# A change to a kernel

A Trainium2 kernel in Tile. Each change is traced through the code before it is run; then its result is given, and at the end why.

## The inputs

From the reference program:

~~~python
D_MODEL = 1024
BATCH = 1
SEQ = 1024
DEPTH = 1
D_CONV = D_MODEL
CONV_WIDTH = 3
HEAD_DIM = 64
HEADS_PER_GROUP = 8
DILATED_GROUPS = ((128, 1), (512, 4), (2048, 16))
N_ATTN_HEADS = HEADS_PER_GROUP * len(DILATED_GROUPS)
D_ATTN = N_ATTN_HEADS * HEAD_DIM
D_ATTN_OUT = HEADS_PER_GROUP * HEAD_DIM
BLOCK = 128
ROT_DIM = HEAD_DIM // 4
ROPE_THETA = 500000.0
PEER_HEADS = 8
PEER_N_KEYS = 128
PEER_N_EXPERTS = PEER_N_KEYS * PEER_N_KEYS
PEER_TOPK = 16
PEER_D_HALF = 128
PEER_D_QUERY = 2 * PEER_D_HALF
PEER_CHUNK = 128
RMS_EPS = 1e-6
kernel_name = "hybrid_gatedconv_dilatedattn_peer"
_drawn_inputs = setup_inputs
def setup_inputs(seed: int = 0) -> dict:
    key = jax.random.key(seed)
    ks = jax.random.split(key, 16)
    f32 = jnp.float32
    d_in = 3 * D_CONV + 3 * D_ATTN + 2 * D_MODEL
    x = jax.random.normal(ks[0], (BATCH, SEQ, D_MODEL), f32)
    offset = jax.random.randint(ks[1], (BATCH, 1), 0, 1024, dtype=jnp.int32)
    positions = (offset + jnp.arange(SEQ, dtype=jnp.int32)[None, :]).astype(jnp.int32)
    norm_mix = 1.0 + 0.01 * jax.random.normal(ks[2], (DEPTH, D_MODEL), f32)
    w_in = jax.random.normal(ks[3], (DEPTH, D_MODEL, d_in), f32) * D_MODEL ** -0.5
    conv_w = jax.random.normal(ks[4], (DEPTH, CONV_WIDTH, D_CONV), f32) * CONV_WIDTH ** -0.5
    w_conv_out = jax.random.normal(ks[5], (DEPTH, D_CONV, D_MODEL), f32) * D_CONV ** -0.5
    w_attn_out = jax.random.normal(ks[6], (DEPTH, D_ATTN_OUT, D_MODEL), f32) * D_ATTN_OUT ** -0.5
    gate_bias = 0.01 * jax.random.normal(ks[7], (DEPTH, 2, D_MODEL), f32)
    w_out = jax.random.normal(ks[8], (DEPTH, D_MODEL, D_MODEL), f32) * D_MODEL ** -0.5
    norm_ffn = 1.0 + 0.01 * jax.random.normal(ks[9], (DEPTH, D_MODEL), f32)
    peer_w_query = jax.random.normal(ks[10], (DEPTH, D_MODEL, PEER_HEADS * PEER_D_QUERY), f32) * D_MODEL ** -0.5
    peer_sub_keys = jax.random.normal(ks[11], (DEPTH, PEER_HEADS, 2, PEER_N_KEYS, PEER_D_HALF), f32) * PEER_D_HALF ** -0.5
    peer_down = jax.random.normal(ks[12], (DEPTH, PEER_N_EXPERTS, D_MODEL), f32) * D_MODEL ** -0.5
    peer_up = jax.random.normal(ks[13], (DEPTH, PEER_N_EXPERTS, D_MODEL), f32) * PEER_HEADS ** -0.5
    final_norm = 1.0 + 0.01 * jax.random.normal(ks[14], (D_MODEL,), f32)
    return {"x": x, "positions": positions, "norm_mix": norm_mix, "w_in": w_in,
            "conv_w": conv_w, "w_conv_out": w_conv_out, "w_attn_out": w_attn_out,
            "gate_bias": gate_bias, "w_out": w_out, "norm_ffn": norm_ffn,
            "peer_w_query": peer_w_query, "peer_sub_keys": peer_sub_keys,
            "peer_down": peer_down, "peer_up": peer_up, "final_norm": final_norm}
def setup_inputs(seed=0):
    import zlib
    import numpy as np
    out = dict(_drawn_inputs(seed))
    spreads = {}
    factors = {'norm_mix': 8.796,
     'gate_bias': 24.18,
     'norm_ffn': 200.0,
     'final_norm': 188.709,
     'w_attn_out': 4.257}
    for name, (base, spread) in spreads.items():
        noise = np.random.default_rng([zlib.crc32(name.encode()), seed]).standard_normal(out[name].shape)
        drawn = base * np.exp(spread * noise) if base else spread * noise
        out[name] = __import__('jax').numpy.asarray(drawn.astype(out[name].dtype))
    for name, factor in factors.items():
        out[name] = (out[name] * factor).astype(out[name].dtype)
    return out
~~~

## The kernel

This version passes the check below. Parts that the changes do not touch are left out, as marked.

~~~python
from contextlib import ExitStack
import concourse.bass as bass
import concourse.tile as tile
from concourse import mybir
from concourse.masks import make_identity
from concourse._compat import with_exitstack
F32 = mybir.dt.float32
F32R = mybir.dt.float32r
I32 = mybir.dt.int32
U32 = mybir.dt.uint32
AF = mybir.ActivationFunctionType
ALU = mybir.AluOpType
AX = mybir.AxisListType
PSUM = bass.MemoryType.PSUM
P = 128
T = 1024
TH = 512
D = 1024
KD = D // P
EPS = 1e-6
NEG = -1.0e30
LOW = -3.0e38
TWO_PI_1 = 6.28125
TWO_PI_2 = 1.935307179586476925286767e-3
MAGIC = 12582912.0
BIGS = 12
ROWS = 4
TC = 32
NB = 4
PACE_B = 2.6
PACE_D = 1.95
AHEAD = 3
LO_B = 0
LO_D = 2
GATES = 4
UPS = 7
HELD = 6
KVB = 1
FILL = ((0, 0, 0, 0), (1, 1, 1, 1), (1, 1, 1, 1))
@with_exitstack
def hybrid_layer(ctx, tc, x, xT, pos, rotc, norm_mix, w_proj, w_v, conv_w, w_conv_out, w_attn_out,
                 gate_bias, w_out, norm_ffn, w_query, sub_keys, down, down_t, up, final_norm, out):
    nc = tc.nc
    V, S, G, PE = nc.vector, nc.scalar, nc.gpsimd, nc.tensor
    const = ctx.enter_context(tc.tile_pool(name="const", bufs=1))
    m8 = ctx.enter_context(tc.tile_pool(name="m8", bufs=BIGS))
    wp = ctx.enter_context(tc.tile_pool(name="wp", bufs=2))
    gt = ctx.enter_context(tc.tile_pool(name="gt", bufs=ROWS))
    ex = ctx.enter_context(tc.tile_pool(name="ex", bufs=1))
    pj = ctx.enter_context(tc.tile_pool(name="pj", bufs=4, space=PSUM))
    psc = ctx.enter_context(tc.tile_pool(name="psc", bufs=2, space=PSUM))
    ppt = ctx.enter_context(tc.tile_pool(name="ppt", bufs=1, space=PSUM))
    ppv = ctx.enter_context(tc.tile_pool(name="ppv", bufs=1, space=PSUM))
    dram = ctx.enter_context(tc.tile_pool(name="dram", bufs=1, space=bass.MemoryType.DRAM))
    mix = ExitStack()
    w2k = mix.enter_context(tc.tile_pool(name="w2k", bufs=2))
    sm = mix.enter_context(tc.tile_pool(name="sm", bufs=2))
    def big(name):
        return m8.tile([P, 4, TH], F32, tag="big", name=name)
    def bigr(name):
        return m8.tile([P, 4, TH], F32R, tag="big", name=name)
    ident = const.tile([P, P], F32, name="ident")
    make_identity(nc, ident)
    ones = const.tile([P, P], F32, name="ones")
    V.memset(ones, 1.0)
    diff = w2k.tile([P, P], F32, tag="t0", name="diff")
    G.iota(diff, pattern=[[1, P]], base=0, channel_multiplier=-1, allow_small_or_imprecise_dtypes=True)
    band = const.tile([P, 2, P], F32, name="band")
    V.tensor_scalar(band[:, 0], diff, 0.0, NEG, op0=ALU.is_lt, op1=ALU.mult)
    V.tensor_scalar(band[:, 1], diff, 0.0, NEG, op0=ALU.is_gt, op1=ALU.mult)
    di = w2k.tile([P, P], I32, tag="t1", name="di")
    G.iota(di, pattern=[[1, P]], base=P, channel_multiplier=-1)
    V.tensor_scalar(di, di, 3, None, op0=ALU.bitwise_and)
    V.tensor_copy(diff, di)
    comb = const.tile([P, 2, P], F32, name="comb")
    V.tensor_scalar(comb[:, 0], diff, 0.0, NEG, op0=ALU.not_equal, op1=ALU.mult)
    V.tensor_tensor(comb[:, 1], comb[:, 0], band[:, 1], op=ALU.min)
    io16 = const.tile([P, 16], F32, name="io16")
    G.iota(io16, pattern=[[1, 16]], base=0, channel_multiplier=0, allow_small_or_imprecise_dtypes=True)
    sel = const.tile([P, 4, P], F32, name="sel")
    G.iota(sel, pattern=[[-2, 4], [-1, 2], [0, 64]], base=0, channel_multiplier=1,
           allow_small_or_imprecise_dtypes=True)
    V.tensor_scalar(sel, sel, 0.0, None, op0=ALU.is_equal)
    rc = const.tile([P, 2], F32, name="rc")
    nc.sync.dma_start(rc, rotc)
    nmix = const.tile([P, KD], F32, name="nmix")
    nc.sync.dma_start(nmix, norm_mix)
    cw = const.tile([P, KD, 3], F32, name="cw")
    nc.sync.dma_start(cw, conv_w)
    gb = const.tile([P, 2, KD], F32, name="gb")
    nc.sync.dma_start(gb, gate_bias)
    halfpi = const.tile([P, 1], F32, name="halfpi")
    V.memset(halfpi, 1.5707963267948966)
    carry = const.tile([P, KD, 2], F32, name="carry")
    V.memset(carry, 0.0)
    iota = const.tile([P, P], F32, name="iota")
    G.iota(iota, pattern=[[1, P]], base=0, channel_multiplier=0, allow_small_or_imprecise_dtypes=True)
    kprev = sm.tile([P, 4, P], F32, bufs=1, name="kprev")
    vprev = sm.tile([P, TH], F32, bufs=1, name="vprev")
    qpad = [sm.tile([P, 2, TH], F32, tag=f"qpad{j}", bufs=1, name=f"qpad{j}") for j in range(2)]
# ... lines 101 to 103 left out
    kv_d = dram.tile([2, 2, P, 4, TH], F32, name="kv_d")
    h1_d = dram.tile([T, D], F32, name="h1_d")
    u2_d = dram.tile([T, D], F32, name="u2_d")
    y_d = dram.tile([2, KD, P, TH], F32, name="y_d")
    g_d = dram.tile([TH // TC, P, P, TC], F32, name="g_d")
    def row_scale(src):
        g = wp.tile([P, D], F32, tag="raw", name="grow")
        nc.sync.dma_start(g, src.to_broadcast([P, D]))
        return g
    wcount = [0]
    def weights(src, n=8, lo_dve=0):
        raw = wp.tile([P, n, D // n], F32, tag="raw", name="raw")
        nc.sync.dma_start(raw, src)
        hi = wp.tile([P, n, D // n], F32R, tag="hi", name="hi")
        S.copy(hi, raw)
        lo = wp.tile([P, n, D // n], F32R, tag="lo", name="lo")
        wcount[0] += 1
        e = V if lo_dve and wcount[0] % lo_dve == 0 else G
        e.tensor_tensor(lo, raw, hi.bitcast(F32), op=ALU.subtract)
        return hi, lo
    def mm3(ps, l, r, first, last):
        PE.matmul(ps, l[0], r[0], start=first, stop=False)
        PE.matmul(ps, l[0], r[1], start=False, stop=False)
        PE.matmul(ps, l[1], r[0], start=False, stop=last)
    def split(hi, lo, src, eng=None):
        S.copy(hi, src)
        (eng or V).tensor_tensor(lo, src, hi.bitcast(F32), op=ALU.subtract)
    def project(w, act, nk=KD):
        ps = pj.tile([P, TH], F32, tag="pj", name="ps")
        for k in range(nk):
            mm3(ps, (w[0][:, k], w[1][:, k]), (act[0][k // 4][:, k % 4], act[1][k // 4][:, k % 4]),
                k == 0, k == nk - 1)
        return ps
    def rstd_of(y, ss, t1):
        V.tensor_scalar(ss, ss, 1.0 / D, EPS, op0=ALU.mult, op1=ALU.add)
        S.sqrt(t1, ss)
        V.reciprocal(y, t1)
        V.tensor_tensor(t1, y, y, op=ALU.mult)
        V.tensor_tensor(t1, t1, ss, op=ALU.mult)
        V.tensor_scalar(t1, t1, -0.5, 1.5, op0=ALU.mult, op1=ALU.add)
        V.tensor_tensor(y, y, t1, op=ALU.mult)
    def tokrow(tiles, tt):
        return tiles[tt // 2].rearrange("p a b -> p (a b)")[:, (tt % 2) * D:(tt % 2) * D + D]
    result = {}
    def natural(t, g):
        if g == 0:
            return t
        return t.rearrange("p (r i) -> p i r", r=4)
    def token_order(t, g):
        if g == 0:
            return t
        return t.rearrange("p (i r) -> p i r", r=4)
    def prologue(half):
        t0 = half * TH
        xh = [big("xh0"), big("xh1")]
        for a in range(2):
            nc.sync.dma_start(xh[a], xT[:, 4 * a:4 * a + 4, t0:t0 + TH])
        pss = pj.tile([P, TH], F32, tag="pj", name="pss")
        for k in range(KD):
            sq = w2k.tile([P, TH], F32, tag="t0", name="sq")
            S.activation(sq, xh[k // 4][:, k % 4], AF.Square)
            PE.matmul(pss, ones, sq, start=(k == 0), stop=(k == KD - 1))
        rs = w2k.tile([P, TH], F32, tag="Sn", bufs=1, name="rs")
        t1 = w2k.tile([P, TH], F32, tag="t1", name="t1")
        ss = w2k.tile([P, TH], F32, tag="t2", bufs=1, name="ss")
        V.tensor_copy(ss, pss)
        rstd_of(rs, ss, t1)
        uhi, ulo = [bigr("uhi0"), bigr("uhi1")], [bigr("ulo0"), bigr("ulo1")]
        for k in range(KD):
            u = w2k.tile([P, TH], F32, tag="t0", name="u")
            V.scalar_tensor_tensor(u, xh[k // 4][:, k % 4], nmix[:, k:k + 1], rs, op0=ALU.mult, op1=ALU.mult)
            split(uhi[k // 4][:, k % 4], ulo[k // 4][:, k % 4], u)
        U = (uhi, ulo)
        pi = w2k.tile([P, TH], I32, tag="t1", name="pi")
        nc.sync.dma_start(pi, pos[:, t0:t0 + TH].to_broadcast([P, TH]))
        ang = w2k.tile([P, TH], F32, tag="t2", bufs=1, name="ang")
        V.tensor_copy(ang, pi)
        V.tensor_scalar(ang, ang, rc[:, 0:1], None, op0=ALU.mult)
        nn = w2k.tile([P, TH], F32, tag="t1", name="nn")
        V.tensor_scalar(nn, ang, 0.15915494309189535, MAGIC, op0=ALU.mult, op1=ALU.add)
        V.tensor_scalar(nn, nn, MAGIC, None, op0=ALU.subtract)
        V.scalar_tensor_tensor(ang, nn, -TWO_PI_1, ang, op0=ALU.mult, op1=ALU.add)
        V.scalar_tensor_tensor(ang, nn, -TWO_PI_2, ang, op0=ALU.mult, op1=ALU.add)
        V.tensor_scalar(ang, ang, 3.1415925, -3.1415925, op0=ALU.min, op1=ALU.max)
        Sn = w2k.tile([P, TH], F32, tag="Sn", bufs=1, name="Sn")
        S.activation(Sn, ang, AF.Sin)
        V.tensor_scalar(Sn, Sn, rc[:, 1:2], None, op0=ALU.mult)
        ab = w2k.tile([P, TH], F32, tag="t1", name="ab")
        S.activation(ab, ang, AF.Abs)
        Cn = w2k.tile([P, TH], F32, tag="Cn", bufs=1, name="Cn")
        S.activation(Cn, ab, AF.Sin, bias=halfpi, scale=-1.0)
        swap = list(range(8, 16)) + list(range(8)) + list(range(16, 32))
        def rotate(dst, ps, g):
            raw = w2k.tile([P, TH], F32, tag="t0", name="rraw")
            S.copy(raw, ps)
            sw = w2k.tile([P, TH], F32, tag="t1", name="sw")
            V.stream_shuffle(sw, raw, swap)
            G.tensor_tensor(sw, sw, Sn, op=ALU.mult)
            V.tensor_tensor(raw, raw, Cn, op=ALU.mult)
            for r, d in dst:
                V.tensor_tensor(natural(d, g), token_order(raw[r], g), token_order(sw[r], g), op=ALU.add)
        result["in", half] = (U, rotate)
    def mixer(half):
# ... lines 207 to 209 left out
        lo_dve = LO_B if half else 0
        fill = list(range(KD))
        def conv(c):
            pc = project(weights(w_proj[8 + c], lo_dve=lo_dve), U)
            cg = w2k.tile([P, TH], F32, tag="t0", name="cg")
            S.copy(cg, pc)
            px = project(weights(w_proj[16 + c], lo_dve=lo_dve), U)
            xc = w2k.tile([P, TH], F32, tag="t1", name="xc")
            S.copy(xc, px)
            z = w2k.tile([P, TH + 2], F32, tag="t2", bufs=1, name="z")
# ... lines 220 to 222 left out
            cv = w2k.tile([P, TH], F32, tag="t0", name="cv")
# ... lines 224 to 228 left out
            bg = w2k.tile([P, TH], F32, tag="t1", name="bg")
# ... lines 230 to 233 left out
        N = []
        stats = []
        for g in range(3):
# ... lines 237 to 241 left out
            pv4 = [pj.tile([P, TH], F32, tag="pj", name=f"pv{b}") for b in range(4)]
            for k2 in range(4):
                w = weights(w_v[g, k2], 2, lo_dve=lo_dve)
                for kk in range(2):
                    k = 2 * k2 + kk
                    for b in range(4):
                        def tok(u):
                            a = u[k // 4][:, k % 4]
                            if g == 0:
                                return a[:, b * P:b * P + P]
                            return a.rearrange("p (i r) -> p r i", r=4)[:, b]
# ... lines 253 to 258 left out
            nm = sm.tile([P, 4, 8], F32, tag=f"nm{g}", bufs=1, name="nm")
            ll = sm.tile([P, 4, 8], F32, tag=f"ll{g}", bufs=1, name="ll")
            stats.append((nm, ll))
            mask = comb if g == 2 else band
            for hp in range(4):
# ... lines 264 to 267 left out
                if half == 1 and g > 0:
                    kp = sm.tile([P, TH], F32, tag="kp", bufs=KVB, name="kp")
                    vp = sm.tile([P, 4, P], F32, tag="vp", bufs=KVB, name="vp")
                    nc.sync.dma_start(kp, kv_d[g - 1, 0, :, hp])
                    nc.sync.dma_start(vp, kv_d[g - 1, 1, :, :, hp * P:hp * P + P])
                pv = ppv.tile([P, 4, P], F32, tag="pv", name="pv")
                for b2, e in ((0, 0), (0, 1), (2, 0), (2, 1)):
# ... lines 275 to 285 left out
                    sc = psc.tile([P, 2, 2, P], F32, tag="sc", name="sc")
                    pm = w2k.tile([P, 2, 2, P], F32, tag="x0", name="pm")
                    mx = sm.tile([P, 2], F32, tag="mx", bufs=3, name="mx")
                    pt = ppt.tile([P, 2, 2, P], F32, tag="pt", name="pt")
                    pts = w2k.tile([P, 2, 2, P], F32, tag="x1", name="pts")
# ... lines 291 to 329 left out
        for g in range(3):
            pair = []
            for j in range(2):
                ps = psc.tile([P, TH], F32, tag="sc", name="pst")
# ... lines 334 to 343 left out
        V.tensor_tensor(low, rws[0][0], rws[1][0], op=ALU.min)
        V.tensor_tensor(low, low, rws[2][0], op=ALU.min)
        den = rbuf[1][:8, 3]
# ... lines 347 to 359 left out
        for hp in range(4):
            acc = w2k.tile([P, TH], F32, tag="t0", name="oacc")
            for g in range(3):
                pb = psc.tile([P, TH], F32, tag="sc", name="pb")
# ... lines 364 to 366 left out
                else:
                    tt = w2k.tile([P, TH], F32, tag="t1", name="ott")
# ... lines 369 to 380 left out
        Y = (yhi, ylo)
        O = ([ohi], [olo])
        mg = [big("mg0"), big("mg1")]
        for c in range(KD):
            sg = []
            for j in range(2):
                pg = project(weights(w_proj[48 + 8 * j + c], lo_dve=lo_dve), U)
                s1 = w2k.tile([P, TH], F32, tag="t0" if j == 0 else "t1", name="s1")
# ... lines 389 to 392 left out
            ys = w2k.tile([P, TH], F32, tag="x0", name="ys")
            S.copy(ys, py)
            V.tensor_tensor(dst, sg[0], ys, op=ALU.mult)
            raw = wp.tile([P, 4, P], F32, tag="raw", name="rawa")
            nc.sync.dma_start(raw, w_attn_out[c])
            hi = wp.tile([P, 4, P], F32R, tag="hi", name="hia")
            lo = wp.tile([P, 4, P], F32R, tag="lo", name="loa")
            split(hi, lo, raw, G)
            pa = project((hi, lo), O, 4)
            ya = w2k.tile([P, TH], F32, tag="x1", name="ya")
            S.copy(ya, pa)
            V.tensor_tensor(sg[1], sg[1], ya, op=ALU.mult)
            V.tensor_tensor(dst, dst, sg[1], op=ALU.add)
            yield 18.4
        mhi, mlo = [bigr("mhi0"), bigr("mhi1")], [bigr("mlo0"), bigr("mlo1")]
        for k in range(KD):
            split(mhi[k // 4][:, k % 4], mlo[k // 4][:, k % 4], mg[k // 4][:, k % 4])
        h1 = [big("h10"), big("h11")]
        for tt in range(4):
            nc.sync.dma_start(tokrow(h1, tt), x[t0 + tt * P:t0 + tt * P + P])
        for n in range(2):
            po = [pj.tile([P, TH], F32, tag="pj", name=f"po{tt}") for tt in range(4)]
            for k2 in range(4):
                w = weights(w_out[n, k2], 2, lo_dve=lo_dve)
                for kk in range(2):
                    k = 2 * k2 + kk
                    for tt in range(4):
                        ts = slice(tt * P, tt * P + P)
                        mm3(po[tt], (mhi[k // 4][:, k % 4, ts], mlo[k // 4][:, k % 4, ts]),
                            (w[0][:, kk], w[1][:, kk]), k == 0, k == KD - 1)
                yield 5.3
            for tt in range(4):
                d = tokrow(h1, tt)[:, n * TH:n * TH + TH]
                V.tensor_tensor(d, d, po[tt], op=ALU.add)
        u2 = [big("u20"), big("u21")]
        nffn = row_scale(norm_ffn)
        for tt in range(4):
            hrow, urow = tokrow(h1, tt), tokrow(u2, tt)
            st = sm.tile([P, 3], F32, tag="st", name="st")
            S.activation(urow, hrow, AF.Square, accum_out=st[:, 0:1])
            rstd_of(st[:, 1:2], st[:, 0:1], st[:, 2:3])
            V.scalar_tensor_tensor(urow, hrow, st[:, 1:2], nffn, op0=ALU.mult, op1=ALU.mult)
            if half == 0:
                nc.sync.dma_start(h1_d[t0 + tt * P:t0 + tt * P + P], hrow)
                nc.sync.dma_start(u2_d[t0 + tt * P:t0 + tt * P + P], urow)
        vhi, vlo = [bigr("vhi0"), bigr("vhi1")], [bigr("vlo0"), bigr("vlo1")]
        for k in range(KD):
            ps = pj.tile([P, TH], F32, tag="pj", name="pst2")
            for tt in range(4):
                PE.transpose(ps[:, tt * P:tt * P + P], tokrow(u2, tt)[:, k * P:k * P + P], ident)
            split(vhi[k // 4][:, k % 4], vlo[k // 4][:, k % 4], ps)
        U2 = (vhi, vlo)
        yield 4.0
        if half == 0:
            prologue(1)
        s_t = [m8.tile([P, 16, P], F32, tag="big", name=f"s_t{tt}") for tt in range(4)]
        for hc in range(16):
            if hc % 4 == 0:
                sk = w2k.tile([P, 4, P], F32, tag="x0", name="sk")
                nc.sync.dma_start(sk, sub_keys[hc // 4])
            pq = project(weights(w_query[hc], lo_dve=lo_dve), U2)
            qt = w2k.tile([P, TH], F32, tag="x1", name="qt")
            S.copy(qt, pq)
            pk = psc.tile([P, 4, P], F32, tag="sc", name="pk")
            for tt in range(4):
                PE.matmul(pk[:, tt], qt[:, tt * P:tt * P + P], sk[:, hc % 4], start=True, stop=True)
            for tt in range(4):
                S.copy(s_t[tt][:, hc], pk[:, tt])
            yield 6.2
        result[half] = (s_t, h1, U2)
    def choose(s_t, last):
        tv = ex.tile([P, 16, 16], F32, tag="tv", name="tv")
        ti = ex.tile([P, 16, 16], U32, tag="ti", name="ti")
        for hc in range(16):
            sv = s_t[:, hc]
            V.max(tv[:, hc, 0:8], sv)
            V.max_index(ti[:, hc, 0:8], tv[:, hc, 0:8], sv)
            V.match_replace(sv, tv[:, hc, 0:8], sv, LOW)
            V.max(tv[:, hc, 8:16], sv)
            V.max_index(ti[:, hc, 8:16], tv[:, hc, 8:16], sv)
            yield 1.0
        vv = tv.rearrange("p (h c) k -> p h c k", c=2)
        tif = ex.tile([P, 2, 8, 16], F32, tag="tif", name="tif")
        V.tensor_copy(tif, ti.rearrange("p (h c) k -> p c h k", c=2))
        e12 = ex.tile([P, 3, 8, 16], F32, tag="e12", bufs=2, name="e12")
        best = e12[:, 2]
        bp = ex.tile([P, 8, 16], U32, tag="bp", name="bp")
        cand = ex.tile([P, 8, 64], F32, tag="wk", bufs=2, name="cand")
        for p0, a0, na, nb in ((0, 0, 1, 16), (16, 1, 3, 8), (40, 4, 4, 4), (56, 8, 8, 1)):
            V.tensor_tensor(cand[:, :, p0:p0 + na * nb].rearrange("p h (a b) -> p h a b", a=na),
                            vv[:, :, 0, a0:a0 + na, None].to_broadcast([P, 8, na, nb]),
                            vv[:, :, 1, None, 0:nb].to_broadcast([P, 8, na, nb]), op=ALU.add)
        for h in range(8):
            V.max(best[:, h, 0:8], cand[:, h])
            V.max_index(bp[:, h, 0:8], best[:, h, 0:8], cand[:, h])
            V.match_replace(cand[:, h], best[:, h, 0:8], cand[:, h], LOW)
            V.max(best[:, h, 8:16], cand[:, h])
            V.max_index(bp[:, h, 8:16], best[:, h, 8:16], cand[:, h])
            yield 0.8
        dec = ex.tile([P, 4, 8, 16], F32, tag="wk", bufs=2, name="dec")
        sh, pf = dec[:, 0:2].bitcast(U32), dec[:, 2:4]
        V.tensor_scalar(sh[:, 0], bp, 3, None, op0=ALU.logical_shift_right)
        V.tensor_scalar(sh[:, 1], bp, 2, None, op0=ALU.logical_shift_right)
        paf = ex.tile([P, 2, 8, 16], F32, tag="paf", name="paf")
        ra, rb, pp, m = paf[:, 0], paf[:, 1], pf[:, 0], pf[:, 1]
        V.tensor_copy(pp, bp)
        V.tensor_scalar(ra, sh[:, 0], 1.0, 0.0, op0=ALU.subtract, op1=ALU.max)
        V.scalar_tensor_tensor(ra, sh[:, 1], 6.0, ra, op0=ALU.subtract, op1=ALU.max)
        V.scalar_tensor_tensor(ra, pp, 48.0, ra, op0=ALU.subtract, op1=ALU.max)
        V.tensor_scalar(m, ra, 2.0, None, op0=ALU.mult)
        V.scalar_tensor_tensor(m, ra, 1.0, m, op0=ALU.add, op1=ALU.min)
        V.tensor_scalar(m, m, 2.0, None, op0=ALU.mult)
        V.scalar_tensor_tensor(m, ra, 6.0, m, op0=ALU.add, op1=ALU.min)
        V.tensor_scalar(m, m, 4.0, None, op0=ALU.mult)
        V.scalar_tensor_tensor(m, ra, 48.0, m, op0=ALU.add, op1=ALU.min)
        V.tensor_tensor(rb, pp, m, op=ALU.subtract)
        yield 2.4
        for h in range(8):
            wk = ex.tile([P, 2, 16, 16], F32, tag="wk", bufs=2, name="wkq")
            V.tensor_tensor(wk, paf[:, :, h, :, None].to_broadcast([P, 2, 16, 16]),
                            io16[:, None, None, :].to_broadcast([P, 2, 16, 16]), op=ALU.is_equal)
            G.tensor_tensor(wk, wk, tif[:, :, h, None, :].to_broadcast([P, 2, 16, 16]), op=ALU.mult)
            V.tensor_reduce(e12[:, 0:2, h], wk, AX.X, ALU.add)
            yield 1.2
        gs = ex.tile([P, 8], F32, tag="gs", name="gs")
        ge = ex.tile([P, 8, 16], F32, tag="ge", bufs=GATES + 1, name="ge")
        V.tensor_tensor(ge, best, best[:, :, 0:1].to_broadcast([P, 8, 16]), op=ALU.subtract)
        S.activation(ge, ge, AF.Exp)
        V.tensor_reduce(gs, ge, AX.X, ALU.add)
        V.reciprocal(gs, gs)
        V.tensor_tensor(ge, ge, gs[:, :, None].to_broadcast([P, 8, 16]), op=ALU.mult)
        if not last:
            V.scalar_tensor_tensor(e12[:, 2], e12[:, 0], 128.0, e12[:, 1], op0=ALU.mult, op1=ALU.add)
            idx = ex.tile([P, P], I32, tag="idx", bufs=GATES, name="idx")
            V.tensor_copy(idx, e12[:, 2].rearrange("p a b -> p (a b)"))
            result["pick"] = (idx, ge.rearrange("p a b -> p (a b)"))
        else:
            sT = ex.tile([P, 3, P], F32, tag="sT", bufs=1, name="sT")
            for j, src in enumerate((e12[:, 0], e12[:, 1], ge)):
                ps = psc.tile([P, P], F32, tag="sc", name="ps_t")
                PE.transpose(ps, src.rearrange("p a b -> p (a b)"), ident)
                S.copy(sT[:, j], ps)
            result["pick"] = sT
    def finish(acc, r, junk, st):
        nfin = row_scale(final_norm)
        S.activation(junk, acc, AF.Square, accum_out=st[:, 0:1])
        rstd_of(st[:, 1:2], st[:, 0:1], st[:, 2:3])
        V.scalar_tensor_tensor(acc, acc, st[:, 1:2], nfin, op0=ALU.mult, op1=ALU.mult)
        nc.sync.dma_start(out[r], acc)
    def experts():
        s_t = result[0][0]
        yield from choose(s_t[0], False)
        picks = [result["pick"]]
        def ahead():
            for tt in range(1, 4):
                yield from choose(s_t[tt], False)
                picks.append(result["pick"])
        pre = ahead()
        for tt in range(4):
            r = slice(tt * P, tt * P + P)
            idx, gate = picks[tt]
            ut = ex.tile([P, D], F32, tag="ut", name="ut")
            nc.sync.dma_start(ut, u2_d[r])
            acc = ex.tile([P, D], F32, tag="acc", name="acc")
            nc.sync.dma_start(acc, h1_d[r])
            a = ex.tile([P, P], F32, tag="a", name="a")
            for e in range(P):
                row = gt.tile([P, D], F32, tag="row", name="row")
                G.indirect_dma_start(out=row, out_offset=None, in_=down,
                                     in_offset=bass.IndirectOffsetOnAxis(ap=idx[:, e:e + 1], axis=0))
                V.tensor_tensor_reduce(out=row, in0=row, in1=ut, scale=1.0, scalar=0.0, op0=ALU.mult,
                                       op1=ALU.add, accum_out=a[:, e:e + 1])
                yield 1.0
                next(pre, 0)
            S.activation(a, a, AF.Gelu)
            V.tensor_tensor(a, a, gate, op=ALU.mult)
            for e in range(P):
                row = gt.tile([P, D], F32, tag="row", name="rowu")
                G.indirect_dma_start(out=row, out_offset=None, in_=up,
                                     in_offset=bass.IndirectOffsetOnAxis(ap=idx[:, e:e + 1], axis=0))
                V.scalar_tensor_tensor(acc, row, a[:, e:e + 1], acc, op0=ALU.mult, op1=ALU.add)
                yield 1.0
            st = ex.tile([P, 3], F32, tag="st", name="st")
            finish(acc, r, ut, st)
    def dense():
        s_t, h1, U2 = result[1]
        mix.close()
        den = ctx.enter_context(tc.tile_pool(name="den", bufs=2))
        NG = P // NB
        gas = {}
        def hidden(q):
            ga = big("ga")
            for ii in range(NB):
                ps = project(weights(down_t[NB * q + ii], lo_dve=LO_D), U2)
                S.activation(ga[:, ii], ps, AF.Gelu)
                yield 5.3
            gas[q] = ga
        for tt in range(4):
            for _ in choose(s_t[tt], True):
                yield 0.0
            sT = result["pick"]
            for c in range(tt * P // TC, (tt + 1) * P // TC):
                stg = [den.tile([P, 32, TC], F32, tag="stg", bufs=UPS, name="stg") for _ in range(4)]
                for t4 in range(TC // 4):
                    ps = psc.tile([P, 4, P], F32, tag="sc", name="psg")
                    for t in range(4):
                        kk = (c * TC + t4 * 4 + t) % P
                        i1, i2, gv = (sT[:, j, kk:kk + 1] for j in range(3))
                        a = den.tile([P, P], F32, tag="oa", bufs=3, name="oa")
                        V.tensor_scalar(a, iota, i1, gv, op0=ALU.is_equal, op1=ALU.mult)
                        if t % 2 == 0:
                            b = den.tile([P, P], F32, tag="ob", bufs=3, name="ob")
                            S.activation(b, iota, AF.Abs, bias=i2, scale=-1.0)
                            S.activation(b, b, AF.Relu, bias=ones[:, 0:1], scale=-1.0)
                        else:
                            b = den.tile([P, P], F32, tag="oc", bufs=3, name="oc")
                            G.tensor_scalar(b, iota, i2, None, op0=ALU.is_equal)
                        PE.matmul(ps[:, t], b, a, start=True, stop=True)
                    for w in range(4):
                        S.copy(stg[w][:, :, t4 * 4:t4 * 4 + 4],
                               ps[:, :, 32 * w:32 * w + 32].rearrange("p t i -> p i t"))
                    yield 0.9
                for w in range(4):
                    nc.sync.dma_start(g_d[c, :, 32 * w:32 * w + 32], stg[w])
            if tt < AHEAD:
                yield from hidden(tt)
        tc.no_sync_barrier()
        keep = [(psc, "sc"), (psc, "sc"), (ppt, "pt"), (ppv, "pv"), (pj, "pj"), (pj, "pj")][:HELD]
        held = [p.tile([P, TH], F32, tag=t, name=f"held{k}") for k, (p, t) in enumerate(keep)]
        for q in range(NG):
            if q + AHEAD < NG:
                yield from hidden(q + AHEAD)
            gg = m8.tile([P, TH // TC, NB, TC], F32, tag="big", name="gg")
            nc.sync.dma_start(gg, g_d[:, :, NB * q:NB * q + NB].rearrange("c j i t -> j c i t"))
            ga = gas.pop(q)
            hh, hl = bigr("hh"), bigr("hl")
            for ii in range(NB):
                v = ga[:, ii].rearrange("p (c t) -> p c t", t=TC)
                V.tensor_tensor(v, v, gg[:, :, ii], op=ALU.mult)
                split(hh[:, ii], hl[:, ii], ga[:, ii])
            for n in range(2):
                us = []
                for ii in range(NB):
                    raw = wp.tile([P, TH], F32, tag="raw", name="rawu")
                    nc.sync.dma_start(raw, up[(NB * q + ii) * P:(NB * q + ii + 1) * P, n * TH:n * TH + TH])
                    uu = den.tile([P, 2, TH], F32R, tag="stg", bufs=UPS, name="uu")
                    uh, ul = uu[:, 0], uu[:, 1]
                    split(uh, ul, raw, G)
                    us.append((uh, ul))
                for tt in range(4):
                    ts = slice(tt * P, tt * P + P)
                    hold = 4 * (1 - n) + tt
                    stay = hold < HELD
                    ps = held[hold] if stay else pj.tile([P, TH], F32, tag="pj", name="psu")
                    for ii in range(NB):
                        mm3(ps, (hh[:, ii, ts], hl[:, ii, ts]), us[ii], ii == 0 and not (stay and q > 0),
                            ii == NB - 1 and not (stay and q < NG - 1))
                    if not stay or q == NG - 1:
                        d = tokrow(h1, tt)[:, n * TH:n * TH + TH]
                        V.tensor_tensor(d, d, ps, op=ALU.add)
                    yield 2.6
        for tt in range(4):
            st = den.tile([P, 3], F32, tag="st", name="st")
            junk = den.tile([P, D], F32, tag="stg", bufs=UPS, name="junk")
            finish(tokrow(h1, tt), slice(TH + tt * P, TH + tt * P + P), junk, st)
    prologue(0)
    for _ in mixer(0):
        pass
    side = experts()
    due = 0.0
    def main():
        for c in mixer(1):
            yield c / PACE_B
        for c in dense():
            yield c / PACE_D
    for step in main():
        due += step
        while due > 0:
            k = next(side, None)
            if k is None:
                due = -1e9
            else:
                due -= k
    for _ in side:
        pass
def kernel(**inputs):
    import numpy as np
    import concourse.bacc as bacc
    from concourse.bass_utils import run_bass_kernel_spmd
    i = {n: np.asarray(a) for n, a in inputs.items()}
    x = i["x"][0]
    w_in = i["w_in"][0]
    proj = np.concatenate([w_in[:, :6144], w_in[:, 7680:]], axis=1)
    def chunks(w, k):
        return w.reshape(k, P, -1, P).transpose(2, 1, 0, 3)
    def moving(w):
        return w.reshape(4, 2, P, -1, TH).transpose(3, 0, 2, 1, 4)
    inv = np.array([1.0, 500000.0 ** -0.125, 500000.0 ** -0.25, 500000.0 ** -0.375, 500000.0 ** -0.5,
                    500000.0 ** -0.625, 500000.0 ** -0.75, 500000.0 ** -0.875], np.float32)
# ... lines 692 to 697 left out
    arrays = {
# ... lines 699 to 713 left out
        "down": i["peer_down"][0],
        "down_t": i["peer_down"][0].reshape(P, P, KD, P).transpose(0, 3, 2, 1),
        "up": i["peer_up"][0],
        "final_norm": i["final_norm"].reshape(1, D),
    }
    arrays = {f"in_{n}": np.ascontiguousarray(a) for n, a in arrays.items()}
    nc = bacc.Bacc("TRN2", target_bir_lowering=False, num_devices=1)
    args = [nc.dram_tensor(n, a.shape, mybir.dt.from_np(a.dtype), kind="ExternalInput").ap()
            for n, a in arrays.items()]
    out = nc.dram_tensor("out_0", (T, D), F32, kind="ExternalOutput").ap()
# ... lines 724 to 728 left out
~~~

## The check

Each version is built for the chip and then run in the instruction-level simulator with its race detector on. The run must end, and the outputs must be finite and agree with the reference within bounds. A version can fail by a data race, a semaphore race, a deadlock, NaN or inf, wrong values, a read of memory that it has not written, or a refusal by the build. The simulator fills memory that was never written with NaN and refuses most reads of bytes that still belong to an earlier tile. Tile gives a tile its slot at its first write; tiles of one tag take their slots in the order in which the code first writes them, while other ready work may be reordered; a deadlock over slots is found when the kernel is built.

## Change 1, to the kernel above

~~~diff
--- before.py
+++ after.py
@@ -29,10 +29,16 @@
 NB = 4
 PACE_B = 2.6
 PACE_D = 1.95
-AHEAD = 3
+PACE_C = 2.4
+RATE_G = 0.75
+STORED = 16
+AHEAD = 2
+LATE = 3
 LO_B = 0
 LO_D = 2
-GATES = 4
+LO_C = 4
+ONE_ACT = (0, 1, 2)
+GATES = 2
 UPS = 7
 HELD = 6
 KVB = 1
@@ -105,6 +111,8 @@
     h1_d = dram.tile([T, D], F32, name="h1_d")
     u2_d = dram.tile([T, D], F32, name="u2_d")
     y_d = dram.tile([2, KD, P, TH], F32, name="y_d")
+    s_d = dram.tile([3, P, 16, P], F32, name="s_d")
+    a_d = dram.tile([STORED, P, NB, TH], F32, name="a_d")
     g_d = dram.tile([TH // TC, P, P, TC], F32, name="g_d")
     def row_scale(src):
         g = wp.tile([P, D], F32, tag="raw", name="grow")
@@ -145,6 +153,7 @@
     def tokrow(tiles, tt):
         return tiles[tt // 2].rearrange("p a b -> p (a b)")[:, (tt % 2) * D:(tt % 2) * D + D]
     result = {}
+    picked = []
     def natural(t, g):
         if g == 0:
             return t
@@ -446,6 +455,7 @@
         if half == 0:
             prologue(1)
         s_t = [m8.tile([P, 16, P], F32, tag="big", name=f"s_t{tt}") for tt in range(4)]
+        first = choose(lambda hc: s_t[0][:, hc], False, picked)
         for hc in range(16):
             if hc % 4 == 0:
                 sk = w2k.tile([P, 4, P], F32, tag="x0", name="sk")
@@ -458,13 +468,29 @@
                 PE.matmul(pk[:, tt], qt[:, tt * P:tt * P + P], sk[:, hc % 4], start=True, stop=True)
             for tt in range(4):
                 S.copy(s_t[tt][:, hc], pk[:, tt])
+            if half == 0:
+                next(first)
             yield 6.2
+        if half == 0:
+            for tt in range(1, 4):
+                nc.sync.dma_start(s_d[tt - 1], s_t[tt])
+            for _ in first:
+                pass
         result[half] = (s_t, h1, U2)
-    def choose(s_t, last):
+    busy = [iter(())]
+    def choose(column, last, picks):
+        def begin():
+            for _ in busy[0]:
+                pass
+            busy[0] = gen
+            yield from gen
+        gen = choosing(column, last, picks)
+        return begin()
+    def choosing(column, last, picks):
         tv = ex.tile([P, 16, 16], F32, tag="tv", name="tv")
         ti = ex.tile([P, 16, 16], U32, tag="ti", name="ti")
         for hc in range(16):
-            sv = s_t[:, hc]
+            sv = column(hc)
             V.max(tv[:, hc, 0:8], sv)
             V.max_index(ti[:, hc, 0:8], tv[:, hc, 0:8], sv)
             V.match_replace(sv, tv[:, hc, 0:8], sv, LOW)
@@ -525,14 +551,14 @@
             V.scalar_tensor_tensor(e12[:, 2], e12[:, 0], 128.0, e12[:, 1], op0=ALU.mult, op1=ALU.add)
             idx = ex.tile([P, P], I32, tag="idx", bufs=GATES, name="idx")
             V.tensor_copy(idx, e12[:, 2].rearrange("p a b -> p (a b)"))
-            result["pick"] = (idx, ge.rearrange("p a b -> p (a b)"))
+            picks.append((idx, ge.rearrange("p a b -> p (a b)")))
         else:
             sT = ex.tile([P, 3, P], F32, tag="sT", bufs=1, name="sT")
             for j, src in enumerate((e12[:, 0], e12[:, 1], ge)):
                 ps = psc.tile([P, P], F32, tag="sc", name="ps_t")
                 PE.transpose(ps, src.rearrange("p a b -> p (a b)"), ident)
                 S.copy(sT[:, j], ps)
-            result["pick"] = sT
+            picks.append(sT)
     def finish(acc, r, junk, st):
         nfin = row_scale(final_norm)
         S.activation(junk, acc, AF.Square, accum_out=st[:, 0:1])
@@ -540,17 +566,21 @@
         V.scalar_tensor_tensor(acc, acc, st[:, 1:2], nfin, op0=ALU.mult, op1=ALU.mult)
         nc.sync.dma_start(out[r], acc)
     def experts():
-        s_t = result[0][0]
-        yield from choose(s_t[0], False)
-        picks = [result["pick"]]
-        def ahead():
-            for tt in range(1, 4):
-                yield from choose(s_t[tt], False)
-                picks.append(result["pick"])
-        pre = ahead()
+        def stored(tt):
+            part = {}
+            def column(hc):
+                if hc % 2 == 0:
+                    part[0] = ex.tile([P, 2, P], F32, tag="sv", bufs=2, name="sv")
+                    nc.sync.dma_start(part[0], s_d[tt - 1, :, hc:hc + 2])
+                return part[0][:, hc % 2]
+            return column
         for tt in range(4):
             r = slice(tt * P, tt * P + P)
-            idx, gate = picks[tt]
+            pre = choose(stored(tt + 1), False, picked) if tt < 3 else iter(())
+            def early(e):
+                if e >= 2 * P - LATE * 34 and (2 * P - e) % LATE == 0:
+                    next(pre, 0)
+            idx, gate = picked[tt]
             ut = ex.tile([P, D], F32, tag="ut", name="ut")
             nc.sync.dma_start(ut, u2_d[r])
             acc = ex.tile([P, D], F32, tag="acc", name="acc")
@@ -563,7 +593,7 @@
                 V.tensor_tensor_reduce(out=row, in0=row, in1=ut, scale=1.0, scalar=0.0, op0=ALU.mult,
                                        op1=ALU.add, accum_out=a[:, e:e + 1])
                 yield 1.0
-                next(pre, 0)
+                early(e)
             S.activation(a, a, AF.Gelu)
             V.tensor_tensor(a, a, gate, op=ALU.mult)
             for e in range(P):
@@ -572,6 +602,9 @@
                                      in_offset=bass.IndirectOffsetOnAxis(ap=idx[:, e:e + 1], axis=0))
                 V.scalar_tensor_tensor(acc, row, a[:, e:e + 1], acc, op0=ALU.mult, op1=ALU.add)
                 yield 1.0
+                early(P + e)
+            for _ in pre:
+                pass
             st = ex.tile([P, 3], F32, tag="st", name="st")
             finish(acc, r, ut, st)
     def dense():
@@ -583,45 +616,74 @@
         def hidden(q):
             ga = big("ga")
             for ii in range(NB):
-                ps = project(weights(down_t[NB * q + ii], lo_dve=LO_D), U2)
+                ps = project(weights(down_t[NB * q + ii], lo_dve=LO_D if q >= STORED else LO_C), U2)
                 S.activation(ga[:, ii], ps, AF.Gelu)
                 yield 5.3
-            gas[q] = ga
-        for tt in range(4):
-            for _ in choose(s_t[tt], True):
-                yield 0.0
-            sT = result["pick"]
-            for c in range(tt * P // TC, (tt + 1) * P // TC):
-                stg = [den.tile([P, 32, TC], F32, tag="stg", bufs=UPS, name="stg") for _ in range(4)]
-                for t4 in range(TC // 4):
-                    ps = psc.tile([P, 4, P], F32, tag="sc", name="psg")
-                    for t in range(4):
-                        kk = (c * TC + t4 * 4 + t) % P
-                        i1, i2, gv = (sT[:, j, kk:kk + 1] for j in range(3))
-                        a = den.tile([P, P], F32, tag="oa", bufs=3, name="oa")
-                        V.tensor_scalar(a, iota, i1, gv, op0=ALU.is_equal, op1=ALU.mult)
-                        if t % 2 == 0:
-                            b = den.tile([P, P], F32, tag="ob", bufs=3, name="ob")
-                            S.activation(b, iota, AF.Abs, bias=i2, scale=-1.0)
-                            S.activation(b, b, AF.Relu, bias=ones[:, 0:1], scale=-1.0)
-                        else:
-                            b = den.tile([P, P], F32, tag="oc", bufs=3, name="oc")
-                            G.tensor_scalar(b, iota, i2, None, op0=ALU.is_equal)
-                        PE.matmul(ps[:, t], b, a, start=True, stop=True)
+            if q < STORED:
+                nc.sync.dma_start(a_d[q], ga)
+            else:
+                gas[q] = ga
+        def fetch(q):
+            ga = gas[q] = big("ga")
+            nc.sync.dma_start(ga, a_d[q])
+        def routes():
+            for tt in range(4):
+                chosen = []
+                yield from choose(lambda hc: s_t[tt][:, hc], True, chosen)
+                sT = chosen[0]
+                for c in range(tt * P // TC, (tt + 1) * P // TC):
+                    stg = [den.tile([P, 32, TC], F32, tag="stg", bufs=UPS, name="stg") for _ in range(4)]
+                    for t4 in range(TC // 4):
+                        ps = psc.tile([P, 4, P], F32, tag="sc", name="psg")
+                        for t in range(4):
+                            kk = (c * TC + t4 * 4 + t) % P
+                            i1, i2, gv = (sT[:, j, kk:kk + 1] for j in range(3))
+                            a = den.tile([P, P], F32, tag="oa", bufs=3, name="oa")
+                            V.tensor_scalar(a, iota, i1, gv, op0=ALU.is_equal, op1=ALU.mult)
+                            if t in ONE_ACT:
+                                b = den.tile([P, P], F32, tag="ob", bufs=3, name="ob")
+                                S.activation(b, iota, AF.Abs, bias=i2, scale=-1.0)
+                                S.activation(b, b, AF.Relu, bias=ones[:, 0:1], scale=-1.0)
+                            else:
+                                b = den.tile([P, P], F32, tag="oc", bufs=3, name="oc")
+                                G.tensor_scalar(b, iota, i2, None, op0=ALU.is_equal)
+                            PE.matmul(ps[:, t], b, a, start=True, stop=True)
+                        for w in range(4):
+                            S.copy(stg[w][:, :, t4 * 4:t4 * 4 + 4],
+                                   ps[:, :, 32 * w:32 * w + 32].rearrange("p t i -> p i t"))
+                        yield 1.1
                     for w in range(4):
-                        S.copy(stg[w][:, :, t4 * 4:t4 * 4 + 4],
-                               ps[:, :, 32 * w:32 * w + 32].rearrange("p t i -> p i t"))
-                    yield 0.9
-                for w in range(4):
-                    nc.sync.dma_start(g_d[c, :, 32 * w:32 * w + 32], stg[w])
-            if tt < AHEAD:
-                yield from hidden(tt)
+                        nc.sync.dma_start(g_d[c, :, 32 * w:32 * w + 32], stg[w])
+        build = routes()
+        debt = 0.0
+        order = []
+        for k in range(max(STORED, NG - STORED)):
+            order += [q for q in (STORED + k,) if q < NG] + [q for q in (k,) if q < STORED]
+        first = [q for q in order[:AHEAD] if q >= STORED]
+        for q in list(range(STORED)) + first:
+            for c in hidden(q):
+                yield c / PACE_C
+                debt += c * RATE_G
+                while debt > 0:
+                    k = next(build, None)
+                    debt = debt - k if k is not None else -1e9
+        for _ in build:
+            yield 0.0
         tc.no_sync_barrier()
+        for q in order[:AHEAD]:
+            if q < STORED:
+                fetch(q)
         keep = [(psc, "sc"), (psc, "sc"), (ppt, "pt"), (ppv, "pv"), (pj, "pj"), (pj, "pj")][:HELD]
         held = [p.tile([P, TH], F32, tag=t, name=f"held{k}") for k, (p, t) in enumerate(keep)]
-        for q in range(NG):
-            if q + AHEAD < NG:
-                yield from hidden(q + AHEAD)
+        for n_q, q in enumerate(order):
+            start, end = n_q == 0, n_q == NG - 1
+            if n_q + AHEAD < NG:
+                nxt = order[n_q + AHEAD]
+                if nxt < STORED:
+                    fetch(nxt)
+                else:
+                    for c in hidden(nxt):
+                        yield c / PACE_D
             gg = m8.tile([P, TH // TC, NB, TC], F32, tag="big", name="gg")
             nc.sync.dma_start(gg, g_d[:, :, NB * q:NB * q + NB].rearrange("c j i t -> j c i t"))
             ga = gas.pop(q)
@@ -645,12 +707,12 @@
                     stay = hold < HELD
                     ps = held[hold] if stay else pj.tile([P, TH], F32, tag="pj", name="psu")
                     for ii in range(NB):
-                        mm3(ps, (hh[:, ii, ts], hl[:, ii, ts]), us[ii], ii == 0 and not (stay and q > 0),
-                            ii == NB - 1 and not (stay and q < NG - 1))
-                    if not stay or q == NG - 1:
+                        mm3(ps, (hh[:, ii, ts], hl[:, ii, ts]), us[ii], ii == 0 and not (stay and not start),
+                            ii == NB - 1 and not (stay and not end))
+                    if not stay or end:
                         d = tokrow(h1, tt)[:, n * TH:n * TH + TH]
                         V.tensor_tensor(d, d, ps, op=ALU.add)
-                    yield 2.6
+                    yield 2.6 / PACE_D
         for tt in range(4):
             st = den.tile([P, 3], F32, tag="st", name="st")
             junk = den.tile([P, D], F32, tag="stg", bufs=UPS, name="junk")
@@ -663,8 +725,7 @@
     def main():
         for c in mixer(1):
             yield c / PACE_B
-        for c in dense():
-            yield c / PACE_D
+        yield from dense()
     for step in main():
         due += step
         while due > 0:
~~~

### Trace

1. The diff, hunk by hunk:
   - Constants: `STORED=16`, `AHEAD=2`, `GATES=2`, `LATE=3`, `ONE_ACT`, and new pacing values.
   - DRAM tiles: `s_d` [3,P,16,P] and `a_d` [16,P,NB,TH].
   - A shared list `picked`.
   - `mixer`: a chooser `first` on `s_t[0]`, one step per `hc` in half 0. `s_t[1..3]` then go to `s_d` by DMA.
   - `choose`: becomes a wrapper over `choosing` with a `busy` cell. It takes a column function and a list.
   - `experts`: columns come back through the new tag "sv" ([P,2,P], bufs=2), and choosing for `tt+1` is spread by `early`.
   - `dense`: `hidden` stores groups 0..15 to `a_d`, `fetch` reloads them, and `routes` runs interleaved. The order of `q` is permuted, with start and end flags taken from `n_q`.
   - `main` forwards `dense` unscaled.

2. SBUF. "sv" adds 2 x 2 x 128 x 4 = 2048 bytes per partition. `idx` goes from 4 to 2 buffers of 512 bytes, saving 1024. `ge` goes from 5 to 3 buffers of 512 bytes, saving 1024. The net change is 0 bytes. `a_d` is 16 MiB of HBM and `s_d` is 3 MiB, so space does not decide anything.

3. Chooser in half 0. Is each column written before it is read?
   - At hc=0, `S.copy(s_t[tt][:, hc], pk[:, tt])` runs for all four tiles before `next(first)`, which reads `s_t[0][:, 0]`. At hc=15 the same holds for column 15.
   - The first stage of `choosing` has exactly 16 yields, so 16 calls stop at the yield of column 15.
   - `match_replace` changes only `s_t[0]`, while `s_d` takes tiles 1..3, which stay unmodified.
   - In half 1 `first` is created but never advanced. `begin()` is a generator, so `busy[0]` is untouched. `choose` is defined before `mixer` runs.

4. Single-buffer tags `tv`, `ti`, `tif`, `bp`, `paf` in `ex`. Can two choosers be open at once and each wait for the other's slot?
   - `for _ in busy[0]: pass` completes the earlier chooser before a new one writes anything.
   - Case: `routes` is at column 7 and `experts` reaches e=154. The first `next(pre, 0)` drains the `routes` generator, which is suspended and not executing, because `main` is at a yield. Its `sT` is appended to `chosen`. When `routes` resumes, `yield from gen` ends at once and `chosen[0]` exists.
   - Reverse case: `routes` starts while `pre` is half done. Draining appends the pick to `picked`, and the later `for _ in pre` ends.
   - The lambda's `tt` belongs to the suspended `routes` frame, so it keeps its value. This suspicion closes.

5. `early`: the condition is e >= 256 - 102 = 154 with (256-e)%3 == 0. The steps are e=154, 157, ..., 253, which is 34 calls. The chooser has 16+8+1+8 = 33 yields, and the 34th call finishes it. `for _ in pre` covers any rest, so `picked[tt+1]` exists at the next trip. At tt=3, `iter(())` returns the default.

6. `idx` with two buffers. `idx(0)` is read through the up loop, and `idx(1)` is written near its end. `idx(2)` is written in tt=1 after e=154, when the last reader of `idx(0)` is earlier in the code. Two suffice. For `ge`, gate tt is consumed at e=128 by `V.tensor_tensor(a, a, gate, op=ALU.mult)`, before choosing for tt+1 can begin. At most gate tt+1 and one `routes` tile are live, against three buffers.

7. "sv": `s_d[tt - 1, :, hc:hc + 2]` with tt=1..3 gives indices 0..2, and hc=14 gives 14:16. Both columns are DMA-written before `V.max`. The older tile's last reader precedes the third allocation. The completion wait through DRAM comes from Tile's tracking of the `s_d` tile.

8. "big" slots, 12 in all.
   - End of mixer(0): four `v` tiles, four `U` tiles and four `s_t` make 12. The three `s_t` DMAs and the chooser release them by lines already traced, so mixer(1) gets more room than before.
   - Start of dense: `s_t` 4, `h1` 2 and `U2` 4 are 10. `hidden(0)` makes 11 and `hidden(1)` 12. `hidden(2)` can take the slot of `ga` 0 after `nc.sync.dma_start(a_d[q], ga)`, an earlier line.
   - Group 16 stays live. By the end of `routes` all `s_t` are released. Then `h1` 2 + `U2` 4 + gas 16 and 0 = 8.
   - Main loop, n_q=0: `hidden(17)` is 9, `gg` 10, `hh` 11, `hl` 12. At n_q=1: gas 0 and 17 give 8, `fetch(1)` 9, `gg` 10, `hh` 11, `hl` 12, with the previous `hh` and `hl` released by earlier matmuls.
   - The old `AHEAD=3` counts to 13. That resolves: the products for ii=1..3 need only `ga` and `gg`, can run while `hl` waits, and so release `gg`. The new count is looser.

9. PSUM.
   - `psg`, `ps_t` and `held` share psc's two buffers. `held[0]` and `held[1]` take them for the whole loop, so is any "sc" tile written later? In `dense`, only `routes` and a last-mode chooser use "sc" before `held`, and `for _ in build` empties them before `held` is created. `experts` choosers use `last=False` and no PSUM.
   - pj has four buffers, two of them held, leaving two for `hidden` and `psu`.
   - `sT` has one buffer, and its readers for tt all precede the next chooser.

10. Order and flags.
    - `order` is 16,0,17,1,...,31,15: 32 distinct groups. `first` is [16] and the initial fetch is 0, so `gas` holds 16 and 0. Then n_q=0 adds 17, n_q=1 fetches 1, and n_q=29 fetches 15. Every `gas.pop(q)` finds its entry.
    - A held tile gets start only at n_q=0 and stop at n_q=31, where `end` also triggers the add. `gg`, `up` and `down_t` all use the true `q`, so the sum only changes order.
    - Banks held across groups carry one accumulation each, so no other start flag clears them. The Trainium skill's PSUM page says a starting matmul clears the bits of its whole bank and quadrants; each `held` tile is a full bank of 2 KiB.

11. `a_d` and `g_d`. Groups 0..15 are all written before `fetch(0)`, and `fetch` for q=1..15 follows. Shape [P,4,TH] matches `ga`, both F32. The DMA page says that same-queue DMAs are not ordered, so the read needs the write's completion. Both sides name the same pool tile `a_d`, whose dependency Tile turns into a semaphore wait. `g_d` rows are complete after `build` is drained.

12. Interleaving inside `dense`. `stg` has seven buffers and each c uses four; the fourth tile of the next c waits on a DMA already traced. `uu` of the same 4 KiB size follows later. "ob" now serves t=0,1,2 with three buffers, each released by its matmul. For t=1, `Relu(1 - |iota - i2|)` gives the same one-hot as `is_equal`. `debt` becomes -1e9 only when `build` is exhausted, otherwise the final loop drains it. `mix.close()` still precedes `den`, and no chooser uses `w2k` or `sm`.

13. Weighing. Lines 207 to 209 and parts of `kernel` are left out, but nothing printed in the changed code depends on them. The riskiest access is the chooser's single-buffer state shared between `experts` and `routes`, closed by `for _ in busy[0]: pass`. The next is the reload `nc.sync.dma_start(ga, a_d[q])`, closed by the tracked DRAM tile and the order of the loops. No fault follows from the steps, so the forecast is a pass.

Verdict before the run: it passes the check (chance of passing: 88 in 100).

### Result

The version passed the check.

## Why change 1 passed

A near version was refused by the build:

~~~text
ValueError: Not enough space for pool "sm" with 16.90625 kb per partition, max_allocated=0 in MemoryType.SB. There was 13.875 kb per partition left
  Pool allocated at kernel.py:63
  line 786, in kernel: hybrid_layer(tc, *args, out)
~~~

From that version to this one:

~~~diff
--- before.py
+++ after.py
@@ -39,5 +39,5 @@
 LO_C = 4
 ONE_ACT = (0, 1, 2)
-GATES = 4
+GATES = 2
 UPS = 7
 HELD = 6
@@ -570,8 +570,8 @@
             part = {}
             def column(hc):
-                if hc % 4 == 0:
-                    part[0] = ex.tile([P, 4, P], F32, tag="sv", bufs=2, name="sv")
-                    nc.sync.dma_start(part[0], s_d[tt - 1, :, hc:hc + 4])
-                return part[0][:, hc % 4]
+                if hc % 2 == 0:
+                    part[0] = ex.tile([P, 2, P], F32, tag="sv", bufs=2, name="sv")
+                    nc.sync.dma_start(part[0], s_d[tt - 1, :, hc:hc + 2])
+                return part[0][:, hc % 2]
             return column
         for tt in range(4):
~~~

What the near version broke was SBUF space. `sm` is the last SBUF pool opened before the mixer, so growth in `ex` shows up there.

The near version had `GATES = 4` and a four-column "sv". The message says that `sm` wanted 16.90625 KiB and 13.875 KiB was left, a shortfall of 3.03125 KiB. The two hunks recover 4 KiB:
- `GATES = 2` drops two `idx` and two `ge` buffers of 512 bytes each, 2 KiB in all.
- `ex.tile([P, 2, P], F32, tag="sv", bufs=2, name="sv")` takes 2 KiB where [P, 4, P] took 4 KiB.

By that sum 17.875 KiB is left, 0.96875 KiB more than `sm` needs. Against the earlier passing kernel, "sv" adds 2 KiB and `GATES` returns 2 KiB. The deciding rule, that a pool must fit in what remains, comes from the message.

Two pick buffers are enough because the choice for `tt + 1` is made during trip `tt`. `if e >= 2 * P - LATE * 34` opens it at e=154, after the gate is consumed, and `idx` of `tt + 2` is not written until the next trip. The single-buffered chooser tags stay safe through `for _ in busy[0]: pass`. The two-column load matches `hc % 2`, so each column is loaded before `V.max` reads it.

The trace in hindsight. The forecast was right. Step 2 decided the space question: its net change of 0 bytes recounts correctly, and step 6 shows why two `idx` and three `ge` buffers suffice. Its conclusion, "space does not decide anything", holds for this version, because a net change of 0 bytes to a kernel that fits still fits. It does not show how thin the margin was: only 0.96875 KiB was spare, and the near version, 4 KiB larger, was refused for space. The recounts in steps 5 (34 calls, 33 yields), 8 (12 "big" slots) and 10 (32 groups) hold. The result settles, for the build and simulator, the shared chooser state, the "big" and PSUM slots, and the `a_d` reload. Behaviour on a chip is not run.

To carry over. When a change adds a tile tag to a nearly full SBUF and pays for it by cutting `bufs` elsewhere, sum both in bytes against the last pool's remainder, then check that each cut tag's live tiles still fit its buffers.
